# A change to a kernel

A Trainium2 kernel in raw Bass. Each change is traced through the code before it is run; then its result is given, and at the end why.

## The inputs

From the reference program:

~~~python
D_MODEL = 1024
BATCH = 1
SEQ = 512
DEPTH = 1
POOL_WIDTH = D_MODEL // 2
POOL_GROUPS = 4
POOL_GROUP_DIM = POOL_WIDTH // POOL_GROUPS
POOL_WINDOWS = (2, 4, 8, 16)
LRU_WIDTH = D_MODEL
LRU_HEADS = 16
LRU_HEAD_DIM = LRU_WIDTH // LRU_HEADS
CONV_WIDTH = 4
RG_C = 8.0
IN_COLS = POOL_WIDTH + 2 * LRU_WIDTH + 2 * D_MODEL
N_GROUPS = 4
EXP_PER_GROUP = 4
N_EXP = N_GROUPS * EXP_PER_GROUP
TOP_K = 2
D_EXPERT = D_MODEL // 2
EPS = 1e-6
GMLP_WIDTH = 512
GMLP_GROUPS = 8
GMLP_HEAD = GMLP_WIDTH // GMLP_GROUPS
CHUNK = 128
S5_WIDTH = 256
S5_GROUP_CH = 16
S5_GROUPS = S5_WIDTH // S5_GROUP_CH
S5_STATE = 64
P_TOTAL = 2 * GMLP_WIDTH + S5_WIDTH + 2 * D_MODEL
N_EXPERTS = 16
CAPACITY_FACTOR = 2
EXPERT_FF = 2048
_drawn_inputs = setup_inputs
def setup_inputs(seed=0):
    out = dict(first_inputs(seed))
    for name, value in second_inputs(seed + 1).items():
        if name != "x":
            out[name + "_2"] = value
    return out
def setup_inputs(seed=0):
    import zlib
    import numpy as np
    out = dict(_drawn_inputs(seed))
    spreads = {}
    factors = {'pool_scale': 2.757,
     'rg_b_r': 8.0,
     'rg_b_i': 8.0,
     'router_group_b': 4.047,
     'router_expert_b': 4.092,
     'norm1_g_2': 3.02,
     'b_gate_2': 8.0,
     'gmlp_ln_g_2': 5.746,
     'gmlp_ln_b_2': 5.042,
     's5_lam_re_2': 64.0,
     's5_lam_im_2': 22.321,
     's5_log_dt_2': 25.376,
     's5_b_re_2': 34.48,
     's5_b_im_2': 22.747,
     's5_c_re_2': 31.416,
     's5_c_im_2': 30.712,
     's5_b_glu_2': 24.683,
     'norm2_g_2': 3.649,
     'final_g_2': 7.57}
    for name, (base, spread) in spreads.items():
        noise = np.random.default_rng([zlib.crc32(name.encode()), seed]).standard_normal(out[name].shape)
        drawn = base * np.exp(spread * noise) if base else spread * noise
        out[name] = __import__('jax').numpy.asarray(drawn.astype(out[name].dtype))
    for name, factor in factors.items():
        out[name] = (out[name] * factor).astype(out[name].dtype)
    return out
~~~

## The kernel

This version passes the check below. Parts that the changes do not touch are left out, as marked.

~~~python
from contextlib import ExitStack
import concourse.bass as bass
from concourse import mybir
F32 = mybir.dt.float32
BF16 = mybir.dt.bfloat16
U32 = mybir.dt.uint32
ALU = mybir.AluOpType
ACT = mybir.ActivationFunctionType
AX = mybir.AxisListType
P = 128
D = 1024
T = 512
KT = D // P
NS = 4
NX = 3
FEW = 96
PAIR = 2 * FEW
CH = 4096
# ... lines 19 to 30 left out
def offsets(items):
    at, out = 0, {}
# ... lines 33 to 37 left out
O2, N2 = offsets(PK2)
O3, N3 = offsets(PK3)
OC, NC = offsets(CON)
# ... lines 41 to 46 left out
class Rms:
    def __init__(self, sems):
        self.sq, self.sa, self.ss, self.sd, self.xg, self.h = sems
class Turn:
    def __init__(self, sems, u):
        self.x, self.tx, self.ta, self.tv = sems
        self.e, self.t = 8 * u, 12 * u
def sl(i, n=T):
    return slice(i * n, (i + 1) * n)
def build(nc, A, out):
    ctx = ExitStack()
    with ctx:
        PE, AC, DV, PO, SP = nc.tensor, nc.scalar, nc.vector, nc.gpsimd, nc.sync
# ... lines 60 to 62 left out
        def sem(name):
            return ctx.enter_context(nc.semaphore(name))
        ring = sb("ring", NS * CH)
        XT = sb("XT", KT * T)
        con = sb("con", NC)
        ARN = 53100 - (NS * CH + KT * T + NC)
        AR = sb("AR", ARN)
# ... lines 70 to 76 stand in the diff
            return con[:, o:o + w]
        ident, ones, eps = cc("ident"), cc("ones"), cc("eps")
        class Area:
            def __init__(self, at):
                self.at = at
            def __call__(self, n):
                self.at += n
                assert self.at <= ARN, (self.at, ARN)
                return AR[:, self.at - n:self.at]
        s_ring = [sem(f"s_ring{i}") for i in range(NS + 4 + NX)]
        s_con, s_g1, s_p1, s_pn = sem("s_con"), sem("s_g1"), sem("s_p1"), sem("s_p2_p3")
        s_x = [sem(f"s_x{i}") for i in range(3)]
        s_xr, s_gr = sem("s_x_turned"), sem("s_gain_rows")
        s_h2d = sem("s_h2_rows")
        s_out = sem("s_out")
        s_dv, s_po = sem("s_dve_chain"), sem("s_pool_chain")
        dv, po = Count(), Count()
# ... lines 94 to 104 left out
        s_ya, s_pp, s_o = sem("pe_ya"), sem("pe_sevenths"), sem("pe_o")
        fj_g, fj_u, fj_d = sem("moe_gate"), sem("moe_up"), sem("moe_down")
        b_s, b_v, b_u, b_ga, b_ya = sem("pe2_s"), sem("pe2_v"), sem("pe2_u"), sem("pe2_ga"), sem("pe2_ya")
        b_glu, b_yb, b_o = sem("pe2_glu"), sem("pe2_yb"), sem("pe2_o")
        e_gu, e_dn = sem("pe_ec_gu"), sem("pe_ec_down")
        loads, at = [], {}
# ... lines 111 to 145 left out
        load("2gb1", kcols(win2, 2816, 512), s_pp, 182)
        load("2o0", kcols(A["w_out_2"], 0, 512), b_o, 7)
        load("2o1", kcols(A["w_out_2"], 512, 512), b_o, 8)
        n_ec = len(loads)
        for e in range(16):
            for c in range(4):
                load(f"cg{e}.{c}", runs(A["w_gate_2"][e], 256 * c, 2), e_gu, 8 * e + 2 * c + 1)
                load(f"cu{e}.{c}", runs(A["w_up_2"][e], 256 * c, 2), e_gu, 8 * e + 2 * c + 2)
            for c in range(4):
                load(f"cd{e}.{c}", runs(A["w_down_2"][e], 512 * c, 4), e_dn, 4 * e + c + 1)
        RT = 760
        X0 = 2 * KT * T
        X4 = N1 - 2560
# ... lines 159 to 172 stand in the diff
        def weights(name, k):
            n = at[name]
            return place(n)[:, 0:loads[n].width].rearrange("p (k n) -> p k n", k=k), s_ring[slot[n]], 16 * turn[n]
        def sp_load(n):
            s, x = slot[n], loads[n]
            before = [m for m in range(n) if slot[m] == s]
            if before:
                SP.wait_ge(loads[before[-1]].done, loads[before[-1]].count)
            dst = place(n)[:, 0:x.width]
            if len(x.src.shape) == 3:
                dst = dst.rearrange("p (k n) -> p k n", k=x.src.shape[1])
            SP.dma_start(dst, x.src).then_inc(s_ring[s], 16)
        def matmuls(ps, pairs):
            for i, (l, r) in enumerate(pairs):
                x = PE.matmul(ps, l, r, start=i == 0, stop=i == len(pairs) - 1)
            return x
        def cols(w, c0, rhs, nk):
            return [(w[:, k, c0:c0 + P], rhs[:, sl(k)]) for k in range(nk)]
        def idle_products(ps, n):
            for i in range(n):
                PE.matmul(ps[:, 0:384], ident, con[:, 0:384], start=True, stop=True)
        def transposes(ps, srcs):
            for i, s in enumerate(srcs):
                x = PE.transpose(ps[:, sl(i, P)], s, ident)
            return x
# ... lines 198 to 210 left out
        area = Area(0)
# ... lines 212 to 215 left out
        area = Area(X4 + CH)
        M, HT, YB = area(KT * T), area(KT * T), area(KT * T)
        x0 = area.at
        U, XC, T2, I = area(4 * 515), area(2048), area(2048), area(2048)
# ... lines 220 to 249 left out
        UP = [M[:, 528 * g:528 * g + 528] for g in range(4)]
# ... lines 251 to 254 left out
        area = Area(X4 + CH + KT * T)
# ... lines 256 to 258 left out
        g2r, gfr = gr[:, 0:D], gr[:, D:2 * D]
        assert area.at == X5
        H2K = area(4096)
# ... lines 262 to 268 left out
        XF, SQ = area(KT * T), area(D)
        FX = XF
        ss1 = area(4)
# ... lines 272 to 293 left out
        (dt, er, th, kk, sn, sh, em1, r_, co, fr_, fh, fl, nr, qq, cr, ci, r4, ta, tb_) = (
            s5[:, 16 * i:16 * i + 16] for i in range(19))
# ... lines 296 to 305 left out
        Q1, Q2 = Turn(turn_sems, 0), Turn(turn_sems, 1)
# ... lines 307 to 311 left out
        s_la, s_sp, s_pl = sem("act_lam"), sem("dve_softplus"), sem("pool_setup")
# ... lines 313 to 318 left out
        P_LG, P_SL = 4, 5
        A_GE, A_EX = 1, 2
# ... lines 321 to 462 left out
        def dve_c_scaled():
# ... lines 464 to 470 left out
            op(DV.scalar_tensor_tensor(Ci, Ci, -1.0, s2, ALU.mult, ALU.subtract))
        def act_first(p):
            AC.wait_ge(s_pp, 7 * p + 1)
            AC.activation(st_tiles(p)[0][:, 0:256], bank[st_banks(p)[0]][:, 0:256], ACT.Copy).then_inc(s_pa, 1)
        def act_pair(p, f, *bias):
            lo, hi, _ = st_tiles(p)
# ... lines 477 to 479 left out
        def act_turn(R, a, xf, ps, sq, ss):
            AC.wait_ge(R.tx, R.e + 2 * a + 1)
            AC.activation(halves(xf)[:, 0, :, a, :], ps[:, :].rearrange("p (k t) -> p k t", k=4), ACT.Copy).then_inc(R.ta, 1)
            AC.wait_ge(R.x, R.e + 2 * a + 2)
# ... lines 484 to 494 stand in the diff
        def halves(xf):
            return xf.rearrange("p (h k a t) -> p h k a t", h=2, k=4, a=4)
        def pe_turn(R, i, ps):
            PE.wait_ge(R.x, R.e + i + 1)
            transposes(ps, [XT[:, i * T + k * P:i * T + k * P + P] for k in range(4)]).then_inc(R.tx, 1)
        def act_states():
            AC.wait_ge(s_pn, 16)
            AC.activation(dt, p2("ldt"), ACT.Exp).then_inc(s_5a, 1)
# ... lines 503 to 557 left out
        def x_bank(i):
            return (73 + i) % 8
# ... lines 560 to 583 left out
        def pe_front():
# ... lines 585 to 605 left out
            def gates(half):
                for j in range(4):
                    c = 4 * half + j
                    for i, name in enumerate(("wr", "wi")):
                        t = 2 * j + i
                        if t == 0:
                            PE.wait_ge(s_pv, 25 if half else 15)
                        elif t == (0 if half else 3):
                            PE.wait_ge(s_ypo, 4)
                        elif t >= 5:
                            PE.wait_ge(s_sg, 8 * half + t - 4)
                        PE.wait_ge(s_xc, CONVED[c])
                        matmuls(bank[ri_bank(half, t)][:, :], [(p1(name, c * P, P), XC[:, sl(j)])]).then_inc(s_ri, 1)
# ... lines 619 to 719 left out
            op(DV.tensor_tensor(FX[:, 0:32], lane4, cc("iota128")[:, 0:32], ALU.mult))
            op(DV.tensor_reduce(quart, FX[:, 0:32], AX.X, ALU.add))
            op(DV.tensor_tensor(quart, cc("tok2")[:, 0:1], quart, ALU.subtract))
# ... lines 723 to 725 left out
            DV.tensor_copy(tokb[:, 0:4:2], cc("tok2")[:, 0:4:2])
            op(DV.tensor_scalar(tokb[:, 1:4:2], cc("tok2")[:, 0:4:2], 128.0, None, ALU.add))
# ... lines 728 to 766 left out
        def pair_first(p):
            r2 = bank[st_banks(p)[1]]
            lo, hi, _ = st_tiles(p)
# ... lines 770 to 794 left out
        def dve_front():
# ... lines 796 to 816 left out
            def pooled(g):
                src, d, n = UP[g], 1, 0
                DV.wait_ge(s_up, g + 1)
                while d < 2 << g:
# ... lines 821 to 823 left out
                    src, d, n = dst, 2 * d, n + 1
# ... lines 825 to 961 left out
            for p in range(6, 20):
# ... lines 963 to 979 left out
                if p == 11:
                    DV.wait_ge(s_ri, 16)
                    DV.wait_ge(s_yp, 4)
                    DV.wait_ge(s_pp, 70)
                    DV.wait_ge(s_ybo, 8)
                    h_sums(YB, STY, 4)
            DV.tensor_scalar(tri, cc("iota128"), cc("tok2")[:, 0:1], None, ALU.is_ge).then_inc(s_dv, dv())
# ... lines 987 to 990 left out
            for a in range(4):
                for i in (2 * a, 2 * a + 1):
                    DV.wait_ge(s_o, i + 1)
# ... lines 994 to 1000 stand in the diff
                             ss1.unsqueeze(2).to_broadcast([P, 4, 20]), ALU.mult).then_inc(s_dv, dv())
            DV.wait_ge(s_dv, dv.n)
            DV.tensor_tensor(LG, LG, p1("rb1").unsqueeze(1).to_broadcast([P, 4, 20]), ALU.add).then_inc(s_rv, 1)
            DV.wait_ge(s_rv, V_LG)
            dve_first_max(gl, 4, gmx, goh, gm2, cc("prio4"))
            DV.tensor_tensor(gs, gl, gmx.to_broadcast([P, 4, 4]), ALU.subtract).then_inc(s_rv, 1)
# ... lines 1007 to 1009 left out
            for g in range(4):
                DV.tensor_tensor(em[:, :, 4 * g:4 * g + 4], el[:, :, 4 * g:4 * g + 4],
                                 off[:, :, g:g + 1].to_broadcast([P, 4, 4]), ALU.add).then_inc(s_dv, dv())
# ... lines 1013 to 1020 left out
            DV.tensor_tensor(ex, v2, v1, ALU.subtract).then_inc(s_rv, 1)
# ... lines 1022 to 1052 left out
        def op(x):
            x.then_inc(s_dv, dv())
            DV.wait_ge(s_dv, dv.n)
# ... lines 1056 to 1108 left out
        area = Area(X4 + CH)
# ... lines 1110 to 1114 left out
        area = Area(X5)
        G1 = [area(D) for _ in range(4)]
        area = Area(mark)
        tok2 = area(4).bitcast(BF16)
# ... lines 1119 to 1171 left out
        def quarters(b, nk, jobs):
            for k in range(nk):
                for c, (rows, w) in enumerate(jobs):
                    yield k, c, PE.matmul(b[32 * c:32 * c + 32, :], rows(k), w(k), start=k == 0, stop=k == nk - 1,
                                          tile_position=(0, 32 * c), skip_group_check=True)
# ... lines 1177 to 1315 left out
        def dve_few():
            DV.tensor_copy(tok2, cc("tok2"))
            io = cc("iota128")[:, 1:1 + FEW].unsqueeze(1).to_broadcast([P, 2, FEW])
# ... lines 1319 to 1423 left out
        area = Area(mark)
# ... lines 1425 to 1568 left out
        area = Area(0)
# ... lines 1570 to 1584 left out
        jd = jn[:, 12 + 2 * P:13 + 2 * P]
# ... lines 1586 to 1620 left out
        def tile(name, reader, count):
            t_bank[name] = len(t_read) % 6
            t_read.append((reader, count))
# ... lines 1624 to 1655 left out
        o_order = ("o0", "o1", "o2", "o3", "x0", "x1", "o4", "o5", "x2", "x3", "l0", "o6", "x4", "x5", "l1", "l2", "o7",
                   "x6", "x7", "l3")
        for name in o_order:
            i = int(name[1:])
# ... lines 1660 to 1666 stand in the diff
            if i >= 6:
                PE.wait_ge(t_read[i - 6][0], t_read[i - 6][1])
            return bank[t_bank[name]]
        def tb(*name):
            return bank[t_bank[name if len(name) > 1 else name[0]]][:, :]
        Y5 = [bank[6], bank[7]]
        YA2 = [[bank[3], bank[4]], Y5]
# ... lines 1674 to 1681 left out
        def pe_tp():
            PE.wait_ge(k_tp, 1)
            PE.wait_ge(a_vn, 2)
            for j in range(8):
                PE.matmul(Y5[j // 4][:, sl(j % 4, P)], TP[:, j, :], S4[:, sl(j, P)], start=j % 4 == 0, stop=False,
                          skip_group_check=True)
# ... lines 1688 to 1767 left out
        a_ch, ach = sem("act_chain"), Count()
        def pe_mixer2():
# ... lines 1770 to 1811 left out
            for m in range(4):
                b = pe_bank(("sp", m))
                for a in range(4):
                    for h in range(2):
                        g = 2 * m + h
                        x = PE.matmul(b[64 * h:64 * h + 64, a * P:(a + 1) * P], VN[:, a * T + 64 * g:a * T + 64 * g + 64],
                                      p2("ws", g * P, P), start=True, stop=True, tile_position=(0, 64 * h),
                                      skip_group_check=True)
# ... lines 1820 to 1853 left out
            for p in range(20, 26):
# ... lines 1855 to 1873 left out
                elif p > 22:
# ... lines 1875 to 1877 left out
                    for n in range(*((0, 4), (4, 6), (6, 8))[p - 23]):
                        PE.wait_ge(*((a_gl2, n + 1) if n < 2 else (d_m2, n - 1)))
                        matmuls(Y5[n % 2][:, :], cols(pb, MERGED[n] * P, BB, 2)).then_inc(b_yb, 1)
            wo = [weights(f"2o{h}", 8) for h in range(2)]
            for name in o_order:
                i = int(name[1:])
                if name[0] == "o":
# ... lines 1885 to 1893 left out
                    x.then_inc(b_o, 1)
                elif name[0] == "x":
                    pe_turn(Q2, i, pe_bank(("x", i)))
                else:
                    if i == 0:
# ... lines 1899 to 1905 stand in the diff
            for i in range(8):
                AC.wait_ge(k_bt, k_b4 + i + 1)
                AC.activation(B4[:, i // 2, i % 2, :, :], tb("b4", i).rearrange("p (j c) -> p j c", j=4), ACT.Copy)\
                    .then_inc(k_b4c, 1)
            AC.activation(jd, eps, ACT.Sqrt).then_inc(a_ch, ach())
            for a in range(4):
# ... lines 1912 to 1914 left out
                AC.activation(JS[0], XT[:, sl(a, D)], ACT.Square, accum_out=js1[:, a:a + 1])
                AC.wait_ge(s_jv, V_GX2(a))
                AC.activation(JS[1], JQ[a % 2], ACT.Square, accum_out=js2[:, a:a + 1]).then_inc(s_ja, 1)
                AC.wait_ge(s_jv, V_T(a))
                AC.activation(js2[:, a:a + 1], js2[:, a:a + 1], ACT.Sqrt, bias=eps2, scale=1.0 / D).then_inc(s_ja, 1)
                AC.activation(jr1[:, a:a + 1], js1[:, a:a + 1], ACT.Sqrt, bias=eps, scale=1.0 / D).then_inc(s_ja, 1)
# ... lines 1921 to 1926 left out
                AC.activation(XT[:, sl(a, D)], JQ[a % 2], ACT.Copy, scale=jr1[:, a:a + 1]).then_inc(s_ja, 1)
# ... lines 1928 to 1963 left out
            for p in range(20, 26):
# ... lines 1965 to 1971 left out
                if p == 22:
                    for h in range(2):
                        AC.wait_ge(b_glu, h + 1)
# ... lines 1975 to 1988 stand in the diff
        def dve_join(first, second):
            def gained(a):
                second(a)
                DV.wait_ge(s_x2, a + 1)
                if a >= 2:
                    DV.wait_ge(s_ja, 5 * (a - 2) + 5)
                if a == 0:
                    DV.wait_ge(k_bt, k_b4 + 8)
                DV.tensor_tensor(JQ[a % 2], XT[:, sl(a, D)], gfr, ALU.mult).then_inc(s_jv, 1)
            first(0)
            gained(0)
# ... lines 2000 to 2019 left out
        def dve_mixer2():
# ... lines 2021 to 2039 left out
                op(DV.tensor_tensor(v, v, p2("lng"), ALU.mult))
# ... lines 2041 to 2089 left out
            for p in range(20, 26):
# ... lines 2091 to 2098 left out
                elif p == 22:
                    for h in range(2):
                        DV.wait_ge(a_gl2, h + 1)
                        DV.wait_ge(b_glu, 2)
                        DV.tensor_tensor(BB[:, sl(h)], BB[:, sl(h)], TW[h], ALU.mult).then_inc(d_bb, 1)
                else:
# ... lines 2105 to 2193 stand in the diff
                    PE.wait_ge(d_ge, n + 1)
                    PE.wait_ge(a_ye, n + 1)
                for h in range(2):
                    i = 8 * n + 2 * a + h
                    r = slice(64 * h, 64 * h + 64)
                    if n < 15:
                        if i >= 2:
                            PE.wait_ge(d_co, i - 1)
                    elif a == 0:
                        PE.wait_ge(d_co, i - 1)
                    elif a == 3:
# ... lines 2205 to 2212 stand in the diff
                for c in range(4):
                    for m, name in enumerate(("cg", "cu")):
# ... lines 2215 to 2239 stand in the diff
                for c in range(4):
                    w, s, v = weights(f"cd{n}.{c}", 4)
                    PE.wait_ge(s, v)
                    if c == 0:
                        PE.wait_ge(a_hb, 2 * n + 1)
                    elif c == 2:
                        PE.wait_ge(a_hb, 2 * n + 2)
                    for kk_ in range(4):
                        k = 4 * c + kk_
                        for h in range(2):
# ... lines 2250 to 2275 stand in the diff
                for f in range(2):
                    AC.wait_ge(e_gu, 8 * n + 8)
                    if n >= 2:
                        AC.wait_ge(e_ht, 2 * n - 2)
                    AC.activation(cHE[b][:, sl(f)], GU[f][:, :], ACT.Silu).then_inc(a_si, 1)
                for f in range(2):
                    AC.wait_ge(e_ht, 2 * n + f + 1)
                    if n >= 2:
                        AC.wait_ge(e_dn, 4 * n - 4)
                    AC.activation(cHB[b][:, 8 * f:8 * f + 8, :].rearrange("p (h s) t -> p s h t", h=2),
                                  HB[f][:, :].rearrange("p (s h t) -> p s h t", s=4, h=2), ACT.Copy).then_inc(a_hb, 1)
                AC.wait_ge(e_dn, 4 * n + 4)
                if n >= 2:
                    AC.wait_ge(e_co, 8 * n - 8)
                AC.activation(cYE[b], DN[:, :], ACT.Copy).then_inc(a_ye, 1)
            AC.activation(q4[:, 0, :], eps, ACT.Sqrt)
            for a in range(4):
# ... lines 2293 to 2371 stand in the diff
            for a in range(4):
                combine(15, a)
            DV.wait_ge(s_pn, 48)
            for a in range(4):
                inverse(a)
                DV.wait_ge(f_y, 2 * a + 1)
# ... lines 2378 to 2403 stand in the diff
                SP.wait_ge(f_y, 2 * a + 2)
                n = D if a < 3 else T
                SP.dma_start(out[0, a * P:(a + 1) * P, 0:n], XK[:, a * D:a * D + n]).then_inc(s_out, 16)
            SP.wait_ge(f_y, 9)
            SP.dma_start(out[0, 3 * P:4 * P, T:D], XK[:, 3 * D + T:4 * D]).then_inc(s_out, 16)
            SP.wait_ge(s_out, 80)
# ... lines 2410 to 2414 left out
        for e in (PE, AC, DV, PO, SP):
# ... lines 2416 to 2424 left out
        n_few, dv.n = dv.n, n_dv
# ... lines 2426 to 2430 left out
        assert dv.n == n_few
        pe_mixer2()
        act_mixer2()
        dve_mixer2()
        pool_mixer2()
        sp_mixer2()
# ... lines 2437 to 2443 stand in the diff
    def cols(v, n):
        return np.ascontiguousarray(v.reshape(n, P).T)
    def rows(v):
        return np.broadcast_to(v.reshape(1, -1), (P, v.size))
# ... lines 2448 to 2499 left out
    tok2 = np.stack([np.broadcast_to(np.arange(P, dtype=f)[:, None], (P, 4)),
# ... lines 2501 to 2522 left out
~~~

## The check

Each version is built for the chip and then run in the instruction-level simulator with its race detector on. The run must end, and the outputs must be finite and agree with the reference within bounds. A version can fail by a data race, a semaphore race, a deadlock, NaN or inf, wrong values, a read of memory that it has not written, or a refusal by the build. The simulator fills memory that was never written with NaN and refuses most reads of bytes that still belong to an earlier tile.

## Change 1, to the kernel above

~~~diff
--- before.py
+++ after.py
@@ -70,7 +70,6 @@
         bank = [ctx.enter_context(nc.psum_tensor(f"ps{i}", [P, 512], F32)) for i in range(8)]
         H2D = nc.dram_tensor("h2_rows", [T, D], F32, kind="Internal").ap()
         GAINS = nc.dram_tensor("gain_rows", [1, 2 * D], F32, kind="Internal").ap()
-        H2E = nc.dram_tensor("h2_rows_2", [T, D], F32, kind="Internal").ap()
         YD = nc.dram_tensor("y_rows", [16 * FEW, D], F32, kind="Internal").ap()
         def cc(name):
             o, w = OC[name]
@@ -159,14 +158,13 @@
         X5 = X4 + CH + KT * T + 512 + RT + 2 * D
         bufs = [ring[:, i * CH:(i + 1) * CH] for i in range(NS)] + [AR[:, o:o + CH] for o in (X4, X5)] \
             + [AR[:, X0 + i * CH:X0 + (i + 1) * CH] for i in range(NX)] + [AR[:, 0:CH]]
-        L0 = X0 + (NX + 1) * CH + 72
-        once = {4: AR[:, X0 + NX * CH:X0 + (NX + 1) * CH], 5: AR[:, KT * T:2 * KT * T], 10: AR[:, L0:L0 + CH]}
+        once = {4: AR[:, X0 + NX * CH:X0 + (NX + 1) * CH], 5: AR[:, KT * T:2 * KT * T], 10: AR[:, ARN - CH:ARN]}
         n0, n1 = at["eg0"], n_ec + 2
         slot = [0, 1, 2, 0, 1, 2, 0, 1, 0, 2, 1, 0, 2, 1]
         slot += [(3, 0, 4, 2, 1, 5)[i % 6] for i in range(at["2v"] - n0)]
         slot += [3, 0, 2, 3, 0, 2, 0, 1, 3, 2, 0, 1]
-        slot += [3, 2, 6, 7, 8, 0, 4, 5, 1, 9, 10]
-        slot += [(3, 2, 6, 7, 8, 0, 1, 9)[i % 8] for i in range(len(loads) - n_ec - 11)]
+        slot += [3, 2, 6, 7, 8, 4, 10, 0, 5, 1, 9]
+        slot += [(3, 2, 6, 7, 8, 0, 1)[i % 7] for i in range(len(loads) - n_ec - 11)]
         turn = [slot[:n + 1].count(slot[n]) for n in range(len(loads))]
         def place(n):
             return once[slot[n]] if n >= n_ec and slot[n] in once else bufs[slot[n]]
@@ -484,11 +482,12 @@
             AC.activation(sq, XT[:, sl(a, D)], ACT.Square, accum_out=ss[:, a:a + 1]).then_inc(R.ta, 1)
             AC.wait_ge(R.ta, R.t + 3 * a + 2)
             AC.activation(ss[:, a:a + 1], ss[:, a:a + 1], ACT.Sqrt, bias=eps, scale=1.0 / D).then_inc(R.ta, 1)
-        def dve_turn(R, a, xf, ps, ss, rows, g):
+        def dve_turn(R, a, xf, ps, ss):
             DV.wait_ge(R.tx, R.e + 2 * a + 2)
             DV.tensor_copy(halves(xf)[:, 1, :, a, :], ps[:, :].rearrange("p (k t) -> p k t", k=4)).then_inc(R.tv, 1)
             DV.wait_ge(R.ta, R.t + 3 * a + 3)
             DV.reciprocal(ss[:, a:a + 1], ss[:, a:a + 1]).then_inc(R.tv, 1)
+        def dve_rows(R, a, ss, rows, g):
             DV.wait_ge(R.tv, R.t + 3 * a + 2)
             DV.scalar_tensor_tensor(rows, XT[:, sl(a, D)], ss[:, a:a + 1], g, ALU.mult, ALU.mult)\
                 .then_inc(R.tv, 1)
@@ -994,7 +993,8 @@
                     DV.tensor_tensor(XT[:, sl(i)], XT[:, sl(i)], bank[x_bank(i)][:, :], ALU.add).then_inc(Q1.x, 1)
                 if a == 0:
                     dve_states()
-                dve_turn(Q1, a, XF, bank[x_bank(2 * a + 1)], ss1, H2K[:, sl(a, D)], g2r)
+                dve_turn(Q1, a, XF, bank[x_bank(2 * a + 1)], ss1)
+                dve_rows(Q1, a, ss1, H2K[:, sl(a, D)], g2r)
             DV.wait_ge(s_rp, P_LG)
             DV.wait_ge(Q1.tv, 12)
             DV.tensor_tensor(LG, bank[x_bank(0)][:, 0:80].rearrange("p (a n) -> p a n", a=4),
@@ -1660,7 +1660,7 @@
             if name[0] == "o":
                 tile(("o", i), Q2.x, Q2.e + i + 1)
             elif name[0] == "x":
-                tile(("x", i), *((Q2.tv, Q2.t + 3 * (i // 2) + 1) if i % 2 else (Q2.ta, Q2.t + 3 * (i // 2) + 1)))
+                tile(("x", i), *((Q2.tv, Q2.t + 2 * (i // 2) + 1) if i % 2 else (Q2.ta, Q2.t + 3 * (i // 2) + 1)))
         t_at = {name: i for i, name in enumerate(x for x in t_bank if x[0] not in "vs" or x[0] == "v" and x[1] > 1)}
         def pe_bank(name):
             i = t_at[name]
@@ -1899,7 +1899,7 @@
                         PE.wait_ge(a_y5, 2)
                         PE.wait_ge(d_rw, 2)
                     PE.wait_ge(Q2.ta, Q2.t + 3 * i + 1)
-                    PE.wait_ge(Q2.tv, Q2.t + 3 * i + 1)
+                    PE.wait_ge(Q2.tv, Q2.t + 2 * i + 1)
                     matmuls(Y5[0][:, 16 * i:16 * i + 16], [(XF2[:, k * T + i * P:k * T + i * P + P], rw_[:, k, :])
                                                            for k in range(KT)]).then_inc(s_rp, 1)
         def act_mixer2():
@@ -1975,14 +1975,9 @@
                         AC.wait_ge(d_m, 8)
                         AC.activation(TW[h], Y5[h][:, :], ACT.Sigmoid, bias=p2("bglu", h, 1)).then_inc(a_gl2, 1)
             for a in range(4):
-                if a >= 2:
-                    AC.wait_ge(s_h2d, 64 + 16 * a)
-                act_turn(Q2, a, XF2, tb("x", 2 * a), HK[a % 2], ss)
-                AC.wait_ge(Q2.tv, Q2.t + 3 * a + 3)
-                if a == 3:
-                    AC.wait_ge(a_ch, ach.n)
-                    AC.activation(jd, eps, ACT.Exp).then_inc(a_ch, ach())
-                AC.dma_start(H2E[a * P:(a + 1) * P, :], HK[a % 2]).then_inc(s_h2d, 16)
+                act_turn(Q2, a, XF2, tb("x", 2 * a), JK, ss)
+            AC.wait_ge(a_ch, ach.n)
+            AC.activation(jd, eps, ACT.Exp).then_inc(a_ch, ach())
         def pool_mixer2():
             PO.wait_ge(s_x2, 4)
             PO.iota(tau, [[4, 128]], base=0, channel_multiplier=0, allow_small_or_imprecise_dtypes=True).then_inc(s_pl, 1)
@@ -2105,89 +2100,101 @@
                     DV.wait_ge(s_pa, pa_pair(p, 1))
                     for n in range(*((0, 4), (4, 6), (6, 8))[p - 23]):
                         merged(n)
-            DV.wait_ge(s_pn, 32)
+            DV.tensor_scalar(tri2, cc("iota128"), cc("tok2")[:, 0:1], None, ALU.is_ge)
+            DV.memset(one2, 1.0).then_inc(s_dv, dv())
             for a in range(4):
                 for i in (2 * a, 2 * a + 1):
                     DV.wait_ge(b_o, i + 1)
                     DV.tensor_tensor(XT[:, sl(i)], XT[:, sl(i)], tb("o", i), ALU.add).then_inc(Q2.x, 1)
-                dve_turn(Q2, a, XF2, tb("x", 2 * a + 1), ss, HK[a % 2], gn)
+                dve_turn(Q2, a, XF2, tb("x", 2 * a + 1), ss)
         def sp_mixer2():
             for n in range(at["2pa"], n1):
                 if n == at["2glu"]:
                     SP.wait_ge(k_y, 2)
                 if n == at["2gb1"]:
                     SP.wait_ge(s_pp, 154)
-                    SP.dma_start(gn, A["pk3"][:, 0:D]).then_inc(s_pn, 16)
+                    SP.dma_start(g22d.rearrange("p (c k) -> p c k", c=4),
+                                 A["pk3"][0:1, 0:D].rearrange("o (c p k) -> p (o c) k", c=4, k=2),
+                                 allow_slow_non_contiguous=True).then_inc(s_pn, 16)
                 sp_load(n)
             SP.wait_ge(d_m2, 8)
             SP.wait_ge(b_yb, 8)
-            for n in range(n1, n1 + NX):
+            SP.wait_ge(s_pp, 182)
+            for n in range(n1, n1 + NX + 2):
                 sp_load(n)
-            sp_load(n_ec + 6)
         XF2 = H2
         XK = XT
+        YS = AR[:, 0:KT * T]
         area = Area(KT * T)
         cYE, cGE = [area(512) for _ in range(2)], [area(512) for _ in range(2)]
         assert area.at <= X0
         h0 = X0 + NX * CH
         area = Area(h0 + CH)
         ss = area(4)
-        lg = area(64).rearrange("p (a n) -> p a n", a=4)
+        lg = area(64)
+        scores = lg.rearrange("p (a n) -> p a n", a=4)
         q4 = area(4).rearrange("p (a n) -> p a n", a=4)
-        assert area.at == L0
-        gn = area(D)
-        scr, wk = area(512), area(512)
-        XG2_1, XS_1 = area(D), area(D)
-        assert area.at == L0 + CH
-        gat, ixf, ixu = area(64), area(64), area(64)
-        idd, gts, idp = area(16), area(16), area(8)
-        tau2 = area(512)
-        XG2, XS = [area(D), XG2_1], [area(D), XS_1]
-        HK = [XG2[0], XS[0]]
-        gatb, ixb, first_ = (scr[:, 256 + 64 * i:320 + 64 * i] for i in range(3))
+        slots, g22d = area(64).rearrange("p (a n) -> p a n", a=4), area(8)
+        JK = area(D)
+        XS = [JK[:, 512 * i:512 * i + 512].rearrange("p (k s) -> p k s", k=8) for i in range(2)]
+        SEL = [area(256).rearrange("p (a s) -> p a s", a=4) for _ in range(2)]
+        GS = area(512).rearrange("p (a h s) -> p a h s", a=4, h=2)
+        tri2, one2 = area(64).bitcast(BF16), area(64).bitcast(BF16)
+        marks = area(64).bitcast(BF16).rearrange("p (a n) -> p a n", a=4)
+        last_ = area(1)
+        assert area.at <= ARN - N2
+        area.at = ARN - N2 + O2["lng"][0]
+        places_ = area(128).rearrange("p (a n) -> p a n", a=4)
+        gat, gatb = area(64), area(64)
+        wk = area(256)
+        assert area.at <= ARN - CH
+        gn = AR[:, ARN - CH:ARN - CH + D]
         area = Area(h0)
         cHE = [area(1024) for _ in range(2)]
         cHB = [area(1024).rearrange("p (f t) -> p f t", t=64) for _ in range(2)]
         GU, DN, TR, CO = bank[0:4], bank[4], bank[5], bank[6:8]
         HB = (TR, CO[1])
-        s_xe = [sem(f"s_xe{i}") for i in range(2)]
         s_cp, s_ca, s_cv = s_rp, s_ra, sem("dve_choice")
-        P2_LG, P2_SC, P2_IP, P2_ID = P_SL + 4, P_SL + 5, P_SL + 6, P_SL + 7
-        A2_LG, A2_SC = A_EX + 1, A_EX + 2
-        V2_LG, V2_PR, V2_SC, V2_IF, V2_IP, V2_ID = 1, 2, 3, 4, 5, 7
-        e_tx, a_xs, d_ge, a_si, d_he, e_ht, a_hb, a_ye, e_co, d_co = (
-            sem("pe_xs"), sem("act_xs"), sem("dve_ge"), sem("act_silu2"), sem("dve_he2"), sem("pe_ht2"),
+        P2_LG, P2_SC, P2_TH, P2_PS = P_SL + 4, P_SL + 5, P_SL + 6, P_SL + 7
+        A2_LG = A_EX + 1
+        V2_LG, V2_PR, V2_TH, V2_MK = 1, 2, 3, 4
+        e_tx, d_xs, d_ge, a_si, d_he, e_ht, a_hb, a_ye, e_co, d_co = (
+            sem("pe_xs"), sem("dve_xs"), sem("dve_ge"), sem("act_silu2"), sem("dve_he2"), sem("pe_ht2"),
             sem("act_hb2"), sem("act_ye2"), sem("pe_combine"), sem("dve_combine"))
+        d_sel, d_gs, e_gt, d_y = sem("dve_sel"), sem("dve_gs"), sem("pe_gates"), sem("dve_y_added")
         f_sd, f_y = sem("act_last_norm"), sem("dve_last_norm")
-        def xs_bank(j, h):
-            return CO[1] if j == 0 and h else TR
+        def gone(e):
+            return e + 2
         def co_bank(i):
             return CO[i % 2] if i < 120 else bank[(6, 7, 0, 1, 2, 3)[i % 8 % 6]]
         def pe_choice():
             PE.wait_ge(s_cv, V2_PR)
-            for a in range(4):
-                x = PE.transpose(Y5[1 - a // 2][0:16, sl(a % 2, P)], lg[:, a, :], ident)
+            for i in range(2):
+                x = PE.transpose(Y5[1][0:48, sl(i, P)], lg[:, 16 * i:16 * i + 48], ident)
             x.then_inc(s_cp, 1)
-            idle_products(DN, 14)
-            PE.wait_ge(s_cv, V2_IF)
-            for h in range(2):
-                x = PE.matmul(bank[3][64 * h:64 * h + 64, 0:8], ixf[0:16, 0:64], ident[0:16, h:16:2], start=True, stop=True,
-                              tile_position=(0, 64 * h), skip_group_check=True)
+            idle_products(DN, 9)
+            PE.wait_ge(s_cv, V2_TH)
+            PE.transpose(bank[3][:, 0:16], last_[0:16, 0:1].to_broadcast([16, P]), ident[0:16, 0:16]).then_inc(s_cp, 1)
+            idle_products(DN, 1)
+            PE.wait_ge(s_cv, V2_MK)
+            pos = bank[2][:, 0:128].rearrange("p (a n) -> p a n", a=4)
+            for t in range(4):
+                PE.matmul(pos[:, t, :], tri2, marks[:, t, :], start=t == 0, stop=False, skip_group_check=True)
+                if t < 3:
+                    PE.matmul(pos[:, t + 1:4, :], one2, marks[:, t:t + 1, :].to_broadcast([P, 3 - t, 32]), start=False,
+                              stop=False, skip_group_check=True)
+                x = PE.matmul(pos[:, :, 16:32], one2, marks[:, t:t + 1, 0:16].to_broadcast([P, 4, 16]), start=False,
+                              stop=t == 3, skip_group_check=True)
             x.then_inc(s_cp, 1)
-            for h in range(2):
-                for c, l in ((0, ixf), (16, gat)):
-                    x = PE.matmul(bank[2][64 * h:64 * h + 64, c:c + 16], l[0:16, 0:64], ident[0:16, 0:16], start=True,
-                                  stop=True, tile_position=(0, 64 * h), skip_group_check=True)
-            x.then_inc(s_cp, 1)
-            def rows(j):
-                PE.wait_ge(s_xe[j % 2], 16 * (j // 2 + 1))
-                for h in range(2):
-                    if j:
-                        if h == 0:
-                            PE.wait_ge(a_hb, 4 * j - 4 if j > 1 else 2)
-                        PE.wait_ge(a_xs, 2 * j + h)
-                    transposes(xs_bank(j, h), [XG2[j % 2][:, 256 * c + k:256 * c + 256:2] for c in (2 * h, 2 * h + 1) for k in range(2)])\
-                        .then_inc(e_tx, 1)
+            def rows(e):
+                PE.wait_ge(d_sel, e + 1)
+                for k in range(KT):
+                    c = 256 * (k // 2) + k % 2
+                    b = CO[1][:, 64 * k - 256:64 * k - 192] if e == 0 and k > 3 else TR[:, 64 * k:64 * k + 64]
+                    x = matmuls(b, [(XT[:, a * D + c:a * D + c + 255:2], SEL[e % 2][:, a, :]) for a in range(4)])
+                    if e == 0 and k == 3:
+                        x.then_inc(e_tx, 1)
+                x.then_inc(e_tx, 1)
             def combine(n, a):
                 b = n % 2
                 if a == 0:
@@ -2205,8 +2212,6 @@
                         PE.wait_ge(d_co, i - 5)
                     PE.matmul(co_bank(i)[:, :], cGE[b][r, a * P:(a + 1) * P], cYE[b][r, :], start=True, stop=True,
                               tile_position=(64 * h, 0)).then_inc(e_co, 1)
-            PE.wait_ge(s_cv, V2_ID)
-            idle_products(DN, 7)
             rows(0)
             for n in range(16):
                 b = n % 2
@@ -2215,25 +2220,28 @@
                         w, s, v = weights(f"{name}{n}.{c}", 2)
                         PE.wait_ge(s, v)
                         if c == 0 and m == 0:
-                            PE.wait_ge(a_xs, 2 * (n // 2) + 2)
+                            PE.wait_ge(d_xs, gone(n) if n else 1)
                             if n:
                                 PE.wait_ge(d_he, 2 * n)
+                        elif n == 0 and c == 2 and m == 0:
+                            PE.wait_ge(d_xs, 2)
                         for kk_ in range(2):
                             k = 2 * c + kk_
                             for f in range(4):
                                 x = PE.matmul(GU[2 * m + f // 2][64 * (f % 2):64 * (f % 2) + 64, :],
-                                              XS[n // 2 % 2][:, k * P + 64 * b:k * P + 64 * b + 64],
+                                              XS[b][:, k, :],
                                               w[:, kk_, f * 512:(f + 1) * 512], start=k == 0, stop=k == 7,
                                               tile_position=(0, 64 * (f % 2)), skip_group_check=True)
                         x.then_inc(e_gu, 1)
                     if n:
                         combine(n - 1, c)
-                    if c == 1 and (n == 1 or b == 0 and 0 < n < 14):
-                        rows(n // 2 + 1)
+                    if c == 1 and n < 15:
+                        PE.wait_ge(*((d_ge, n) if n else (d_xs, 1)))
+                        rows(n + 1)
                 for f in range(2):
                     PE.wait_ge(d_he, 2 * n + f + 1)
                     if f == 0:
-                        PE.wait_ge(a_xs, 2 * min(n // 2 + 2, 8) if n else 2)
+                        PE.wait_ge(*((d_xs, gone(n + 1)) if n < 15 else (d_ge, n)))
                     elif n:
                         PE.wait_ge(d_co, 8 * n)
                     transposes(HB[f], [cHE[b][:, f * T + s:f * T + T:4] for s in range(4)]).then_inc(e_ht, 1)
@@ -2250,26 +2258,17 @@
                             x = PE.matmul(DN[64 * h:64 * h + 64, :], cHB[b][:, k, :], w[:, kk_, h * 512:(h + 1) * 512],
                                           start=k == 0, stop=k == 15, tile_position=(0, 64 * h), skip_group_check=True)
                     x.then_inc(e_dn, 1)
+                    if c == 0:
+                        PE.wait_ge(d_gs, n + 1)
+                        transposes(TR, [GS[:, a, :, :].rearrange("p h s -> p (h s)") for a in range(4)]).then_inc(e_gt, 1)
             for a in range(4):
                 combine(15, a)
         def act_choice():
             AC.wait_ge(s_cv, V2_LG)
             AC.activation(lg, lg, ACT.Exp).then_inc(s_ca, 1)
-            AC.wait_ge(s_cp, P2_SC)
-            AC.activation(scr[32:48, 0:256], Y5[0][0:16, 0:256], ACT.Copy).then_inc(s_ca, 1)
-            def rows(j):
-                for h in range(2):
-                    AC.wait_ge(e_tx, 2 * j + h + 1)
-                    if h == 0 and j >= 2:
-                        AC.wait_ge(e_gu, 8 * (2 * j - 2))
-                    AC.activation(XS[j % 2][:, sl(h)], xs_bank(j, h)[:, :], ACT.Copy).then_inc(a_xs, 1)
-            rows(0)
             AC.activation(q4[:, 1, :], eps, ACT.Silu)
-            AC.wait_ge(s_h2d, 128)
             for n in range(16):
                 b = n % 2
-                if n == 1 or b == 0 and 0 < n < 14:
-                    rows(n // 2 + 1)
                 if n == 2:
                     AC.wait_ge(e_dn, 4)
                     AC.dma_start(gn, A["pk3"][:, D:2 * D]).then_inc(s_pn, 16)
@@ -2293,79 +2292,104 @@
                 AC.wait_ge(d_co, 8 * 15 + 2 * a + 2)
                 if a >= 1:
                     AC.wait_ge(f_sd, 2 * a - 1)
-                AC.activation(XS[a % 2], XK[:, sl(a, D)], ACT.Square, accum_out=ss[:, a:a + 1]).then_inc(f_sd, 1)
+                AC.activation(JK, XK[:, sl(a, D)], ACT.Square, accum_out=ss[:, a:a + 1]).then_inc(f_sd, 1)
                 AC.wait_ge(f_sd, 2 * a + 1)
                 AC.activation(ss[:, a:a + 1], ss[:, a:a + 1], ACT.Sqrt, bias=eps, scale=1.0 / D).then_inc(f_sd, 1)
         def dve_choice():
-            DV.memset(scr[0:64, 0:256], 0.0)
             DV.wait_ge(s_cp, P2_LG)
-            DV.wait_ge(Q2.tv, Q2.t + 12)
-            DV.tensor_tensor(lg, Y5[0][:, 0:64].rearrange("p (a n) -> p a n", a=4),
+            DV.wait_ge(Q2.tv, Q2.t + 8)
+            DV.tensor_tensor(scores, Y5[0][:, 0:64].rearrange("p (a n) -> p a n", a=4),
                              ss.unsqueeze(2).to_broadcast([P, 4, 16]), ALU.mult).then_inc(s_dv, dv())
             DV.wait_ge(s_dv, dv.n)
-            DV.tensor_reduce(q4[:, :, 0], lg, AX.X, ALU.max).then_inc(s_dv, dv())
-            DV.wait_ge(s_dv, dv.n)
-            DV.tensor_tensor(lg, lg, q4.to_broadcast([P, 4, 16]), ALU.subtract).then_inc(s_cv, 1)
+            DV.tensor_reduce(q4[:, :, 0], scores, AX.X, ALU.max).then_inc(s_dv, dv())
+            DV.wait_ge(s_dv, dv.n)
+            DV.tensor_tensor(scores, scores, q4.to_broadcast([P, 4, 16]), ALU.subtract).then_inc(s_cv, 1)
             DV.wait_ge(s_ca, A2_LG)
-            DV.tensor_reduce(q4[:, :, 0], lg, AX.X, ALU.add).then_inc(s_dv, dv())
+            DV.tensor_reduce(q4[:, :, 0], scores, AX.X, ALU.add).then_inc(s_dv, dv())
             DV.wait_ge(s_dv, dv.n)
             DV.reciprocal(q4, q4).then_inc(s_dv, dv())
             DV.wait_ge(s_dv, dv.n)
-            DV.tensor_tensor(lg, lg, q4.to_broadcast([P, 4, 16]), ALU.mult).then_inc(s_cv, 1)
+            DV.tensor_tensor(scores, scores, q4.to_broadcast([P, 4, 16]), ALU.mult).then_inc(s_cv, 1)
             DV.wait_ge(s_cp, P2_SC)
-            DV.tensor_copy(scr[0:16, 0:256], Y5[1][0:16, 0:256]).then_inc(s_cv, 1)
-            DV.wait_ge(s_cv, V2_SC)
-            DV.wait_ge(s_ca, A2_SC)
-            src = scr
+            src = Y5[1]
             for n in range(8):
                 g8 = gat[0:48, sl(n, 8)]
                 DV.max(g8, src[0:48, 0:256]).then_inc(s_dv, dv())
                 DV.wait_ge(s_dv, dv.n)
-                DV.max_index(ixu[0:48, sl(n, 8)].bitcast(U32), g8, src[0:48, 0:256]).then_inc(s_dv, dv())
                 if n < 7:
-                    DV.match_replace(wk[0:48, 0:256], g8, src[0:48, 0:256], -1.0).then_inc(s_dv, dv())
-                DV.wait_ge(s_dv, dv.n)
+                    op(DV.match_replace(wk[0:48, 0:256], g8, src[0:48, 0:256], -1.0))
                 src = wk
-            ga_, gb_, ia_, ib_, m_ = gat[0:16, :], gatb[0:16, :], ixf[0:16, :], ixb[0:16, :], first_[0:16, :]
-            DV.tensor_copy(gb_, gat[32:48, ::-1])
-            DV.tensor_copy(ia_, ixu.bitcast(U32)[0:16, :])
-            DV.tensor_scalar(ib_, ixu.bitcast(U32)[32:48, ::-1], 256.0, None, ALU.add).then_inc(s_dv, dv())
-            DV.wait_ge(s_dv, dv.n)
-            DV.tensor_tensor(m_, ga_, gb_, ALU.is_ge)
-            DV.tensor_tensor(ia_, ia_, ib_, ALU.subtract).then_inc(s_dv, dv())
-            DV.wait_ge(s_dv, dv.n)
-            DV.tensor_tensor(ia_, ia_, m_, ALU.mult)
-            DV.tensor_tensor(ga_, ga_, gb_, ALU.max).then_inc(s_dv, dv())
-            DV.wait_ge(s_dv, dv.n)
-            DV.tensor_tensor(ia_, ia_, ib_, ALU.add).then_inc(s_cv, 1)
-            DV.wait_ge(s_cp, P2_IP)
-            DV.tensor_copy(idp.bitcast(U32), bank[3][:, 0:8]).then_inc(s_cv, 1)
-            DV.wait_ge(s_cp, P2_ID)
-            DV.tensor_copy(idd, bank[2][:, 0:16]).then_inc(s_cv, 1)
-            DV.tensor_copy(gts, bank[2][:, 16:32]).then_inc(s_cv, 1)
-            DV.wait_ge(s_cv, V2_ID)
-            DV.wait_ge(s_pl, 8)
+            ga_, gb_ = gat[0:16, :], gatb[0:16, :]
+            op(DV.tensor_copy(gb_, gat[32:48, ::-1]))
+            op(DV.tensor_tensor(ga_, ga_, gb_, ALU.max))
+            DV.tensor_reduce(last_[0:16, :], ga_, AX.X, ALU.min).then_inc(s_cv, 1)
+            DV.wait_ge(s_cp, P2_TH)
+            th16 = bank[3][:, 0:16].unsqueeze(1).to_broadcast([P, 4, 16])
+            DV.tensor_tensor(marks[:, :, 0:16], scores, th16, ALU.is_gt)
+            DV.tensor_tensor(marks[:, :, 16:32], scores, th16, ALU.is_equal).then_inc(s_cv, 1)
+            DV.wait_ge(s_cp, P2_PS)
+            DV.wait_ge(s_cv, V2_MK)
+            op(DV.tensor_tensor(places_, bank[2][:, 0:128].rearrange("p (a n) -> p a n", a=4), marks, ALU.mult))
+            op(DV.tensor_tensor(slots, places_[:, :, 0:16], places_[:, :, 16:32], ALU.add))
+            io = cc("iota128")[:, 1:65]
+            def sel(e):
+                if e > 1:
+                    DV.wait_ge(e_tx, gone(e - 2))
+                for a in range(4):
+                    x = DV.tensor_scalar(SEL[e % 2][:, a, :], io, slots[:, a, e:e + 1], ss[:, a:a + 1], ALU.is_equal, ALU.mult)
+                x.then_inc(d_sel, 1)
+            def gates(n):
+                if n:
+                    DV.wait_ge(e_gt, n)
+                for a in range(4):
+                    x = DV.tensor_scalar(GS[:, a, :, :], io.unsqueeze(1).to_broadcast([P, 2, 64]), slots[:, a, n:n + 1],
+                                         scores[:, a, n:n + 1], ALU.is_equal, ALU.mult)
+                x.then_inc(d_gs, 1)
+            def gained(e, k0, k1, ps):
+                DV.tensor_tensor(XS[e % 2][:, k0:k1, :], ps[:, 0:64 * (k1 - k0)].rearrange("p (k s) -> p k s", s=64),
+                                 g22d[:, k0:k1].unsqueeze(2).to_broadcast([P, k1 - k0, 64]), ALU.mult).then_inc(d_xs, 1)
             def combine(n, a):
                 for h in range(2):
                     i = 8 * n + 2 * a + h
                     o = a * D + h * T
                     DV.wait_ge(e_co, i + 1)
-                    if n:
-                        DV.wait_ge(d_co, i - 7)
-                    DV.tensor_tensor(XK[:, o:o + T], XK[:, o:o + T], co_bank(i)[:, :], ALU.add).then_inc(d_co, 1)
+                    if n == 0:
+                        DV.tensor_copy(YS[:, o:o + T], co_bank(i)[:, :]).then_inc(d_co, 1)
+                        continue
+                    DV.wait_ge(*((d_y, a + 1) if n == 14 else (d_co, i - 7)))
+                    y = (YS if n < 14 else XK)[:, o:o + T]
+                    DV.tensor_tensor(y, y, co_bank(i)[:, :], ALU.add).then_inc(d_co, 1)
+            sel(0)
+            sel(1)
+            DV.wait_ge(s_pn, 32)
+            for h in range(2):
+                DV.wait_ge(e_tx, h + 1)
+                gained(0, 4 * h, 4 * h + 4, (TR, CO[1])[h])
             for n in range(16):
                 b = n % 2
-                if n >= 2:
-                    DV.wait_ge(e_co, 8 * n - 8)
-                elif n == 0:
-                    DV.wait_ge(e_gu, 8)
-                DV.tensor_scalar(cGE[b], tau2, idd[:, n:n + 1], gts[:, n:n + 1], ALU.is_equal, ALU.mult).then_inc(d_ge, 1)
-                if n:
-                    for a in range(4):
+                gates(n)
+                for a in range(4):
+                    if n:
                         combine(n - 1, a)
+                    if a == 1 and n < 15:
+                        DV.wait_ge(e_tx, gone(n + 1))
+                        if n:
+                            DV.wait_ge(e_gu, 8 * n)
+                        gained(n + 1, 0, 8, TR)
                 for f in range(2):
                     DV.wait_ge(a_si, 2 * n + f + 1)
                     DV.tensor_tensor(cHE[b][:, sl(f)], cHE[b][:, sl(f)], GU[2 + f][:, :], ALU.mult).then_inc(d_he, 1)
+                if n < 14:
+                    sel(n + 2)
+                DV.wait_ge(e_gt, n + 1)
+                if n > 1:
+                    DV.wait_ge(e_co, 8 * n - 8)
+                DV.tensor_copy(cGE[b], TR[:, :]).then_inc(d_ge, 1)
+                if n == 14:
+                    DV.wait_ge(e_tx, gone(15))
+                    for a in range(4):
+                        DV.wait_ge(d_co, 8 * 13 + 2 * a + 2)
+                        DV.tensor_tensor(XK[:, sl(a, D)], XK[:, sl(a, D)], YS[:, sl(a, D)], ALU.add).then_inc(d_y, 1)
             def inverse(a):
                 DV.wait_ge(f_sd, 2 * a + 2)
                 DV.reciprocal(ss[:, a:a + 1], ss[:, a:a + 1]).then_inc(f_y, 1)
@@ -2378,26 +2402,12 @@
                 for o, n in ((0, D),) if a < 3 else ((0, T), (T, T)):
                     x = XK[:, a * D + o:a * D + o + n]
                     DV.scalar_tensor_tensor(x, x, ss[:, a:a + 1], gn[:, o:o + n], ALU.mult, ALU.mult).then_inc(f_y, 1)
-        def pool_choice():
-            PO.wait_ge(s_cv, V2_LG)
-            PO.iota(tau2, [[1, 512]], base=0, channel_multiplier=0, allow_small_or_imprecise_dtypes=True).then_inc(s_pl, 1)
-            PO.wait_ge(s_cv, V2_IP)
-            PO.wait_ge(s_h2d, 128)
-            for j in range(8):
-                if j == 1:
-                    PO.wait_ge(e_dn, 3)
-                elif j:
-                    PO.wait_ge(e_tx, 2 * j - 2)
-                PO.indirect_dma_start(XG2[j % 2], None, H2E, bass.IndirectOffsetOnAxis(idp[:, j:j + 1].bitcast(U32), 0))\
-                    .then_inc(s_xe[j % 2], 16)
         def sp_choice():
-            sp_load(n_ec + 5)
+            sp_load(n_ec + 7)
+            SP.wait_ge(b_o, 8)
             sp_load(n_ec + 8)
-            SP.wait_ge(b_o, 8)
-            sp_load(n_ec + 7)
+            sp_load(n_ec + 9)
             SP.wait_ge(s_cp, P2_LG)
-            sp_load(n_ec + 9)
-            SP.wait_ge(s_xe[0], 16)
             for n in range(n_ec + 10, len(loads)):
                 sp_load(n)
             for a in range(4):
@@ -2437,7 +2447,6 @@
         pe_choice()
         act_choice()
         dve_choice()
-        pool_choice()
         sp_choice()
 def lay_out(x):
     import numpy as np
~~~

### Trace

1. The hunks, in order.
- The `H2E` DRAM tensor goes.
- Slot 10 moves to `AR[ARN-CH:ARN]`. The first expert slots become 3,2,6,7,8,4,10,0,5,1,9, then a cycle of seven.
- `dve_turn` loses its rows step to `dve_rows`. Q1 calls both, Q2 only the first, so Q2 makes two `tv` increments per tile.
- Tile reader counts and PE waits on `Q2.tv` change.
- ACT squares go into `JK` and the row DMAs go.
- `tri2`, `one2` and a transposed gain `g22d` appear, and SP loads five expert weights early.
- The area after h0+CH is laid out anew; `YS` is `AR[0:4096]`; `places_`, `gat`, `gatb`, `wk` sit in the old "lng" item.
- The choice becomes threshold, marks and prefix matmuls. Gathers become one-hot matmuls, and gates come through `GS` and `TR`.
- Combines 0 to 13 gather in `YS`. `pool_choice` goes and SP is reordered.

2. Do the `tv` counts hold? Q2.t = 12. Q1 makes 3 x 4 = 12, because `dve_rows` is called each time. Q2 makes copy and reciprocal, 13,14 up to 19,20. The odd x tile waits 12+2(i//2)+1, which is the copy; the `l` matmul waits 12+2i+1, the same. `dve_choice` waits 20. `ta` still has 3 per tile. The counts agree.

3. Is `JK` reused on ACT without a wait? `act_turn` waits `R.t + 3a + 2` after its Square, so each Square is complete before the next.

4. Threshold. Two transposes of `lg[:, 16i:16i+48]`: i=0 puts tile 0 in rows 0-15 and tile 2 in rows 32-47; i=1 puts tiles 1 and 3 there, in columns 128-255. Rows 0-15 thus hold tokens 0-255 and rows 32-47 tokens 256-511. The last slice ends at 64, the width of `lg`. Rows 16-31 hold finite copies. Eight rounds of `max` give 64 descending values per half. The elementwise max of A with reversed B is the top 64 of the union, so its minimum is the 64th value. `gat[0:48]` is fully written first. Each `match_replace` is waited for through `op`.

5. Counts of the choice. `s_cp`: P2_LG 9, transposes 10, threshold 11, positions 12. `s_cv`: subtract 1, mult 2, minimum 3, marks 4. `s_ca`: one Exp, A2_LG. All match. Each DVE instruction reads one PSUM operand at most (`th16`, or `pos`, against SBUF).

6. Positions in bank 2. t=0 starts with start=True on columns of tile 0 and clears the bank's bits. `pos[:, 1:4, :]` then overwrites on clear bits, and `pos[:, :, 16:32]` adds on set bits. t=1,2,3 add. `tri2` is iota >= token, so prefixes are inclusive and slots begin at 1, as `io = iota128[:,1:65]` wants. Equal marks get the whole greater-than count, and surplus ties fall above 64 and match nothing. All operands of these products are bf16, and counts up to 512 are exact in fp32 PSUM. The mark test needs bitwise equal scores; fp32 transposes and DVE's fp32 max, `match_replace`, copy and min move them. That closes.

7. Are `tri2` and `one2` ready for PE? The memset increments `s_dv`, and later DVE waits on `dv.n` precede the `s_cv` increment that PE awaits. What lived at those bytes before is in left-out lines.

8. `rows(e)`: the stationary slice `XT[:, a*D+c : +255 : 2]` has 128 columns, with model index 256(k//2)+2m+k%2. `g22d[p, 2c+k]` comes from 256c+2p+k, the same index. Each k group runs start to stop before the next one clears the bits, so no partial sum is lost. Output is 64 columns x 8 = 512, one bank, except that for e=0 half goes to `TR` and half to `CO[1]`. Slot scaling by `ss` times the gain gives the normalized row.

9. `e_tx`: rows(0) gives 2, rows(e) reaches e+2 = `gone(e)`. `d_xs`: 2 for e=0, then e+2. n=0: PE waits 1, and 2 at c=2. Middle n=7: PE waits 9. DVE `gained(8)` writes `XS[0]` after `e_gu` >= 56, which covers expert 6. n=14: gained(15) waits `e_tx` 17. All have producers.

10. Bank `TR`, with three kinds of use per expert. rows(n+1) waits `d_ge` n, the previous gate copy. HB[0] waits `d_xs` gone(n+1). The gate transposes follow `a_hb` 2n+1 at c=0. The gate copy waits `e_gt` n+1. At n=15 HB[0] waits `d_ge` 15. At n=0 rows(1) waits `d_xs` 1, the TR half, while HB[1] (bank 7) has only its wait on `d_he`; HB[0] before it on PE waited for 3, which includes the bank 7 read. Ordered.

11. Does it deadlock? DVE iteration n needs `e_gt` n from PE n-1, then combines n-1 of tiles 0 and 1, then rows(n+1), then combines n-1 of tiles 2 and 3. PE rows(n+1) needs `d_ge` n and `d_sel` n+2, both from the end of DVE iteration n-1. `sel(n+2)` waits `e_tx` n+2, already passed. The gate transpose needs `d_gs` n+1, issued first in the iteration. No cycle.

12. `cGE`: the copy waits `e_co` 8n-8, the combine of n-2. `cGE[0]` (5120 up) also overlaps load +8, cd0.0, in slot 5. `e_gt` 1 comes after the c=0 DN products, so that weight has been read. `cYE[0]` waits `e_dn` 4.

13. `YS` against slot 9 (load +10, cd0.2): combine(0) comes after all DN products of n=0. `cHE` against slot 4 (cu0.2): written after `e_gu` 8. Slots 4, 5, 9 and 10 never recur in the cycle. `gn` over slot 10 (cg0.3) is loaded by ACT after `e_dn` 4.

14. XT is now read until rows(15), while it also takes the result. DVE touches XK only at n=14 after `e_tx` 17 and `d_co` 8*13+2a+2. Combine 14 waits `d_y` a+1, and combine 15 waits i-7. Every expert is added once.

15. `s_pn`: 16, 32 (g22d), 48 (gn). The third DMA follows `e_dn` 4, which depends on DVE having passed 32. No mixed increments.

16. `g22d` at h0+CH+136 falls inside the old `gn` bytes (from +72), written at the same point of SP, so its earlier users are as finished as before. `JK` runs from +144 to +1168, 72 words past old `gn`. Slot 10 now overwrites the tail of the second constants after `d_m2` 8, `b_yb` 8 and `s_pp` 182. Which constants stand there and their last reader are left out. The asserts on `ARN-N2` and `ARN-CH` cannot be summed here: `NC` and `N2` are not printed.

17. Weighing. No printed line shows a fault. The riskiest new access is DVE's update of XK while PE reads XT through `rows(15)`; `DV.wait_ge(e_tx, gone(15))` closes it. What remains is the unseen layout behind slot 10, `JK` and `tri2`, where a data race would be the likeliest failure. The forecast is a pass.

Verdict before the run: it passes the check (chance of passing: 77 in 100).

### Result

The version failed with a data race.

~~~text
RaceCondition: Single-core race (core 0)
WRITE(AR) without proper synchronization with prior op WRITE(AR) which is Activation instruction #363, but this WRITE is only synchronized with Activation instructions through #362.
Prior Instruction I-12395 : ACT Activation out=[dt.float32@AR_set+24645:[[32191, 128], [1, 1]]] in=[dt.float32@con_set+384:[[429, 128], [1, 1]], 0, 1, 0] func=ActivationFunctionType.Silu 
Current Instruction I-12656 : DVE TensorReduce wait:S[act_router]>=3 out=[dt.float32@AR_set+24644:[[32191, 128], [1, 4]]] in=[dt.float32@AR_set+24580:[[32191, 128], [16, 4], [1, 16]]] op=AluOpType.add axis=AxisListType.X  update:S[s_dve_chain]++1
~~~

## Trying a fix

The prior write is the dummy Silu, Activation #363, into `q4[:, 1, :]` at 24645. The current write is the DVE sum over `scores`, whose output `q4[:, :, 0]` covers 24644 to 24647. Its wait, `act_router` >= 3 (`A2_LG`), covers only the Exp, #362. The change removed `AC.wait_ge(s_cp, P2_SC)` and the copies after it. That wait had held the Silu until PE's transposes, which follow `V2_PR`; now the Silu runs right after the Exp, and can also spoil the sum or reciprocal of tile 1. A repair can order it after DVE's last use of `q4`, the multiply that raises `s_cv` to `V2_PR`. Waiting there keeps the scratch address. The final Sqrt into `q4[:, 0, :]` follows in ACT order and needs nothing.

~~~diff
--- before.py
+++ after.py
@@ -2267,4 +2267,5 @@
             AC.wait_ge(s_cv, V2_LG)
             AC.activation(lg, lg, ACT.Exp).then_inc(s_ca, 1)
+            AC.wait_ge(s_cv, V2_PR)
             AC.activation(q4[:, 1, :], eps, ACT.Silu)
             for n in range(16):
~~~

After `V2_PR` DVE no longer reads or writes `q4`, so the Silu cannot meet the sum, the reciprocal or the multiply. The multiply needs only the Exp's increment, which ACT issues before the new wait, so no cycle arises, and no count or space changes. The remaining risk is a second fault hidden behind this one, in left-out layout or in the expert loop, none of which the run had reached. The printed waits there agree, so a pass is likelier. Chance of passing: 80 in 100.

The patched version passed the check.

The run confirms that one wait on `V2_PR` removes the race and that no second fault shows in the check; the patched version was not run on a chip. The words "none of which the run had reached" were too wide: the flagged sum follows DVE's writes of `tri2` and `one2` in order, and also the wait on `Q2.tv` that needs ACT's Squares into `JK`, so part of the new layout had already been used. It cures the fault and keeps the whole change. It gives up only the overlap of the dummy Silu with DVE's sum, reciprocal and multiply. Sending the Silu to `jd`, which ACT already uses for such warm-ups, would need a look at its layout, which is left out.

## Why change 1 failed

A wait covers only what precedes the increment it counts, as the message states. An activation issued after the counted one, with no increment of its own, is ordered against no other engine by that count. Before the change, the removed wait on PE's transposes gave the order.

A chip could be harmed (not run). The engines run independently, and a late Silu could replace a sum or its reciprocal by a tiny value, giving wrong scores for tokens 128 to 255.

The trace in hindsight. Step 5 closed the ACT side with "`s_ca`: one Exp, A2_LG. All match." It counted increments and never asked what the following, increment-free warm-up writes. No step visited the `q4` word.

The diff prints everything needed: the wait removed above the Silu, the name `q4`, and the DVE instructions that use it after `DV.wait_ge(s_ca, A2_LG)`. Step 1 mentioned the new choice but did not list the waits lost with the `scr` Copy and `rows(0)`.

Step 17's "No printed line shows a fault" is therefore false, and its guess that a race would sit in the layout behind slot 10, `JK` or `tri2` missed the place. The patched version passed with that layout untouched. The recounts in steps 2, 9, 12 and 15 hold.

To carry over. When a change removes a block with its waits, take each later instruction on that engine that the waits had held back, even a dummy activation without an increment. Check the bytes that it writes against every other engine's reads and writes, and the bytes that it reads against every other engine's writes, where the removed waits had placed those accesses before it and no remaining wait does.
